# A change to a kernel

A Trainium2 kernel in Tile for eight cores. Each change is traced through the code before it is run; then its result is given, and at the end why.

## The inputs

From the reference program:

~~~python
D_MODEL = 1024
BATCH = 1
SEQ = 2048
DEPTH = 1
D_RNN = D_MODEL
H_R = 16
DH_R = D_RNN // H_R
RG_C = 8.0
CONV_W = 4
D_M = D_MODEL
H_M = 4
DH_M = D_M // H_M
CHUNK = 128
IN_SIZES = [D_RNN, D_RNN, D_M, D_M, D_M, H_M, H_M, D_MODEL, D_MODEL]
D_IN = sum(IN_SIZES)
EPS = 1e-6
kernel_name = "hybrid_rglru_mlstm_gated_block"
_drawn_inputs = setup_float32
def setup_float32(seed: int = 0) -> dict:
    key = jax.random.key(0)
    ks = jax.random.split(key, 24)
    L = DEPTH
    nrm = lambda k, shape, scale: jax.random.normal(k, shape, jnp.float32) * scale
    u = jax.random.uniform(ks[9], (L, D_RNN), jnp.float32, minval=0.9, maxval=0.999)
    s = u ** (1.0 / RG_C)
    rg_lambda = jnp.log(s) - jnp.log1p(-s)
    ml_b_f = jnp.broadcast_to(jnp.linspace(3.0, 6.0, H_M, dtype=jnp.float32), (L, H_M)) + nrm(ks[16], (L, H_M), 0.01)
    return {
        "x": nrm(ks[0], (BATCH, SEQ, D_MODEL), 1.0),
        "g_pre": 1.0 + nrm(ks[1], (L, D_MODEL), 0.05),
        "w_in": nrm(ks[2], (L, D_MODEL, D_IN), D_MODEL ** -0.5),
        "rg_conv_w": nrm(ks[3], (L, CONV_W, D_RNN), CONV_W ** -0.5),
        "rg_conv_b": nrm(ks[4], (L, D_RNN), 0.02),
        "rg_w_a": nrm(ks[5], (L, H_R, DH_R, DH_R), DH_R ** -0.5),
        "rg_b_a": nrm(ks[6], (L, D_RNN), 0.02),
        "rg_w_x": nrm(ks[7], (L, H_R, DH_R, DH_R), DH_R ** -0.5),
        "rg_b_x": nrm(ks[8], (L, D_RNN), 0.02),
        "rg_lambda": rg_lambda,
        "ml_conv_w": nrm(ks[10], (L, CONV_W, D_M), CONV_W ** -0.5),
        "ml_conv_b": nrm(ks[11], (L, D_M), 0.02),
        "ml_w_q": nrm(ks[12], (L, H_M, DH_M, DH_M), DH_M ** -0.5),
        "ml_w_k": nrm(ks[13], (L, H_M, DH_M, DH_M), DH_M ** -0.5),
        "ml_w_v": nrm(ks[14], (L, H_M, DH_M, DH_M), DH_M ** -0.5),
        "ml_b_i": nrm(ks[15], (L, H_M), 0.1),
        "ml_b_f": ml_b_f,
        "ml_norm_g": 1.0 + nrm(ks[17], (L, D_M), 0.05),
        "ml_skip": 1.0 + nrm(ks[18], (L, D_M), 0.05),
        "w_branch_r": nrm(ks[19], (L, D_RNN, D_MODEL), D_RNN ** -0.5),
        "w_branch_m": nrm(ks[20], (L, D_M, D_MODEL), D_M ** -0.5),
        "w_out": nrm(ks[21], (L, D_MODEL, D_MODEL), D_MODEL ** -0.5),
        "g_post": 1.0 + nrm(ks[22], (L, D_MODEL), 0.05),
    }
def setup_float32(seed=0):
    import zlib
    import numpy as np
    out = dict(_drawn_inputs(seed))
    spreads = {}
    factors = {'rg_b_a': 54.384,
     'rg_b_x': 48.522,
     'ml_conv_b': 3.142,
     'ml_b_i': 64.0,
     'ml_skip': 3.763,
     'ml_norm_g': 4.118}
    for name, (base, spread) in spreads.items():
        noise = np.random.default_rng([zlib.crc32(name.encode()), seed]).standard_normal(out[name].shape)
        drawn = base * np.exp(spread * noise) if base else spread * noise
        out[name] = __import__('jax').numpy.asarray(drawn.astype(out[name].dtype))
    for name, factor in factors.items():
        out[name] = (out[name] * factor).astype(out[name].dtype)
    return out
def setup_inputs():
    return {k: jnp.asarray(v).astype(jnp.bfloat16) for k, v in setup_float32(0).items()}
~~~

## The kernel

This version passes the check below.

~~~python
import contextlib
import ml_dtypes
import numpy as np
from concourse import bass, mybir
from concourse.libnrt import PhysicalAddress, get_dma_mask_from_physical, logical_to_physical_core_id
HEADS = ("core_b", "hbm")
def input_shard_spec():
    vec = (None, HEADS)
    return {
        "rg_conv_w": (None, None, HEADS),
        "rg_conv_b": vec,
        "rg_w_a": (None, HEADS, None, None),
        "rg_b_a": vec,
        "rg_w_x": (None, HEADS, None, None),
        "rg_b_x": vec,
        "rg_lambda": vec,
        "ml_conv_w": (None, None, HEADS),
        "ml_conv_b": vec,
        "ml_w_q": (None, HEADS, None, None),
        "ml_w_k": (None, HEADS, None, None),
        "ml_w_v": (None, HEADS, None, None),
        "ml_norm_g": vec,
        "ml_skip": vec,
    }
EPS = 1e-6
G8 = [list(range(8))]
def kernel(tc, ins, outs):
    nc = tc.nc
    bf, f32 = mybir.dt.bfloat16, mybir.dt.float32
    ACT = mybir.ActivationFunctionType
    OP = mybir.AluOpType
    AX = mybir.AxisListType
    out = outs[0]
    pid = nc.sync.partition_id()
    half = pid // 4
    head = pid % 4
    eye = np.eye(128, dtype=np.float32)
    tri = np.triu(np.ones((128, 128), np.float32))
    cons_np = np.concatenate([eye, tri, np.ones((128, 128), np.float32)], axis=1)
    fl = np.zeros((8, 128, 8), np.float32)
    for r in range(8):
        fl[r, :, 0] = r // 4
        fl[r, :, 1 + r % 4] = 1.0
    cons_d = nc.inline_tensor(cons_np, name="cons_tab")
    consb_d = nc.inline_tensor(np.concatenate([eye, tri], axis=1).astype(ml_dtypes.bfloat16), name="consb_tab")
    flag_d = nc.inline_tensor(fl.reshape(8 * 128, 8), name="flag_tab")
    x = ins["x"]
    w_in = ins["w_in"]
    def wseg(off, n):
        return w_in[0, :, bass.ds(off, n)].rearrange("(k p) c -> p k c", p=128)
    with contextlib.ExitStack() as es:
        P = es.enter_context(tc.sbuf_pool(name="per", bufs=1))
        wk = es.enter_context(tc.sbuf_pool(name="wk", bufs=2))
        ps = es.enter_context(tc.psum_pool(name="ps", bufs=4))
        pf = es.enter_context(tc.psum_pool(name="pf", bufs=2))
        pt = es.enter_context(tc.psum_pool(name="pt", bufs=2))
        def T(shape, dt, name, tag=None):
            return P.tile(shape, dt, name=name, tag=tag or name)
        def mmps(name="mm"):
            return ps.tile([128, 512], f32, name=name, tag="mm")
        def flps(name="fl"):
            return pf.tile([128, 512], f32, name=name, tag="fl")
        consb = T([128, 256], bf, "consb")
        nc.scalar.dma_start(out=consb[:], in_=consb_d[:, :])
        idb, trib = consb[:, 0:128], consb[:, 128:256]
        grow = T([8, 128], bf, "grow")
        nc.scalar.dma_start(out=grow[:], in_=ins["g_pre"][0, :].rearrange("(k p) -> k p", p=128))
        w_if8 = T([128, 8, 8], bf, "w_if8")
        nc.scalar.dma_start(out=w_if8[:], in_=w_in[0, :, 5120:5128].rearrange("(k p) c -> p k c", p=128))
        bif8 = T([128, 2, 4], bf, "bif8")
        nc.scalar.dma_start(out=bif8[:, 0, :], in_=ins["ml_b_i"][0, :].partition_broadcast(128))
        nc.scalar.dma_start(out=bif8[:, 1, :], in_=ins["ml_b_f"][0, :].partition_broadcast(128))
        xall = T([128, 8, 1024], bf, "xall", "b16c")
        xh = T([16, 1024], bf, "xh", "kw")
        flag = T([128, 8], f32, "flag")
        w_o = T([128, 8, 258], bf, "w_o", "wB")
        w_mx = T([128, 8, 256], bf, "w_mx", "wA")
        w_rx = T([128, 8, 256], bf, "w_rx", "wC")
        def load_x(i):
            nc.sync.dma_start(out=xall[:, i, :], in_=x[0, bass.ds(half * 1024 + i * 128, 128), :])
        for i in range(3):
            load_x(i)
        nc.sync.dma_start(out=flag[:], in_=flag_d[bass.ds(pid * 128, 128), :])
        nc.sync.dma_start(out=w_o[:, :, 0:256], in_=wseg(4096 + head * 256, 256))
        load_x(3)
        nc.sync.dma_start(out=xh[:], in_=x[0, bass.ds(half * 1008, 16), :])
        nc.sync.dma_start(out=w_rx[:], in_=wseg(head * 256, 256))
        for i in range(4, 8):
            load_x(i)
        prow = T([15, 256], bf, "prow")
        nc.sync.dma_start(out=prow[0:4, :], in_=ins["rg_conv_w"][0, :, :])
        nc.sync.dma_start(out=prow[4:8, :], in_=ins["ml_conv_w"][0, :, :])
        for r, n in enumerate(["rg_conv_b", "rg_b_a", "rg_b_x", "rg_lambda", "ml_conv_b", "ml_norm_g", "ml_skip"]):
            nc.sync.dma_start(out=prow[8 + r:9 + r, :], in_=ins[n][:, :])
        xo = T([128, 2, 1024], bf, "xo")
        for t in range(2):
            nc.sync.dma_start(out=xo[:, t, :], in_=x[0, bass.ds(t * 1024 + pid * 128, 128), :])
        cons = T([128, 384], f32, "cons")
        nc.sync.dma_start(out=cons[:], in_=cons_d[:, :])
        nc.sync.dma_start(out=w_mx[:], in_=wseg(2048 + head * 256, 256))
        w_qkv = {}
        for n in ("ml_w_k", "ml_w_v", "ml_w_q"):
            w_qkv[n] = T([128, 2, 256], bf, n)
            nc.sync.dma_start(out=w_qkv[n][:], in_=ins[n][0, 0, :, :].rearrange("(k p) e -> p k e", p=128))
        w_ga = T([128, 2, 2, 128], bf, "w_ga")
        nc.vector.memset(w_ga[:], 0.0)
        for g, n in enumerate(("rg_w_a", "rg_w_x")):
            for b in range(2):
                nc.sync.dma_start(out=w_ga[b * 64:(b + 1) * 64, g, :, b * 64:(b + 1) * 64], in_=ins[n][0, b::2, :, :].rearrange("m i j -> i m j"))
        w_rz = T([128, 8, 256], bf, "w_rz", "wC")
        nc.sync.dma_start(out=w_rz[:], in_=wseg(1024 + head * 256, 256))
        w_g = []
        for gi in range(2):
            w = T([128, 8, 1024], bf, "w_g%d" % gi, "big%d" % gi)
            for k in range(0, 8, 4):
                nc.sync.dma_start(out=w[:, k:k + 4, :], in_=w_in[0, k * 128:(k + 4) * 128, 5128 + gi * 1024:6152 + gi * 1024].rearrange("(k p) c -> p k c", p=128))
            w_g.append(w)
        w_mz = T([128, 8, 256], bf, "w_mz", "wB")
        nc.sync.dma_start(out=w_mz[:], in_=wseg(3072 + head * 256, 256))
        def load_big(n, tag):
            w = T([128, 8, 1024], bf, n, tag)
            for k in range(0, 8, 4):
                nc.sync.dma_start(out=w[:, k:k + 4, :], in_=ins[n][0, k * 128:(k + 4) * 128, :].rearrange("(k p) c -> p k c", p=128))
            return w
        idf, tri_f, ones_f = cons[:, 0:128], cons[:, 128:256], cons[:, 256:384]
        nbig = T([128, 1], f32, "nbig")
        nc.vector.memset(nbig[:], -1e30)
        mhalf = T([128, 4], f32, "mhalf")
        nc.vector.memset(mhalf[:], -0.5)
        gt = pt.tile([128, 8], bf, name="gt", tag="tr")
        nc.tensor.transpose(out=gt[:], in_=grow[:], identity=idb[0:8, 0:8])
        warm = flps("warm")
        for _ in range(18):
            nc.tensor.matmul(warm[:, 0:256], lhsT=idb, rhs=consb[:], start=True, stop=True)
        gcol = T([128, 8], f32, "gcol")
        nc.vector.tensor_copy(gcol[:], gt[:])
        xT = T([128, 8, 1024], bf, "xT", "b16a")
        xTh = T([128, 8, 3], bf, "xTh")
        xTo = T([128, 8, 256], bf, "xTo")
        junk = T([128, 1024], bf, "junk", "q1")
        def norm_T(src, n, dst, scale_extra=None, cols=slice(0, 128)):
            ss = wk.tile([128, 1], f32, name="ss", tag="ss", bufs=4)
            xs = wk.tile([128, 1024], bf, name="xs", tag="xs", bufs=3)
            nc.scalar.activation(junk[:n, :], src, ACT.Square, scale=1.0 / 32, accum_out=ss[:n, :])
            rs = wk.tile([128, 1], f32, name="rs", tag="rs", bufs=4)
            nc.gpsimd.tensor_scalar(ss[:n, :], ss[:n, :], EPS, None, OP.add)
            nc.gpsimd.tensor_tensor(rs[:n, :], ss[:n, :], mhalf[:n, 0:1], OP.pow)
            if scale_extra is None:
                nc.vector.tensor_scalar(xs[:n, :], src, rs[:n, :], None, OP.mult)
            else:
                nc.vector.tensor_scalar(xs[:n, :], src, rs[:n, :], scale_extra, OP.mult, OP.mult)
            tp = pt.tile([128, 8, 128], bf, name="tp", tag="tr")
            for k in range(8):
                nc.tensor.transpose(out=tp[:, k, 0:n], in_=xs[:n, k * 128:(k + 1) * 128], identity=idb[:n, :n])
            w = cols.stop - cols.start
            nc.vector.tensor_tensor(dst, tp[:, :, cols], gcol[:].unsqueeze(2).to_broadcast([128, 8, w]), OP.mult)
        wsel = wk.tile([128, 8, 2, 4], f32, name="wsel", tag="wsel", bufs=1)
        bif = T([128, 2], f32, "bif")
        to = T([128, 8, 256], bf, "to")
        pre = T([128, 2, 8], f32, "pre")
        def ogate(i):
            p = mmps()
            for k in range(8):
                nc.tensor.matmul(p[:, 0:258], lhsT=xT[:, k, i * 128:(i + 1) * 128], rhs=w_o[:, k, :], start=(k == 0), stop=(k == 7))
            nc.scalar.activation(to[:, i, :], p[:, 0:256], ACT.Tanh, scale=0.5)
            nc.vector.tensor_copy(pre[:, :, i], p[:, 256:258])
        par = T([128, 32], f32, "par")
        parv = par[:].rearrange("p (m r) -> p m r", m=2)
        def pv(mt, r):
            return par[:, mt * 16 + r:mt * 16 + r + 1]
        def diags(row, name, scale):
            dg = T([128, 2, 4, 128], bf, name, name)
            for mt in range(2):
                for wi in range(4):
                    scale(dg[:, mt, wi, :], idb, pv(mt, row + wi))
            return dg
        def proj(w, nh, mt, get=flps):
            p = get()
            for k in range(8):
                nc.tensor.matmul(p[:], lhsT=w[:, k, mt * 128:(mt + 1) * 128], rhs=xT[:, k, nh * 512:(nh + 1) * 512], start=(k == 0), stop=(k == 7))
            return p
        def proj_halo(w, dst, o=0):
            for mt in range(2):
                p = flps()
                for k in range(8):
                    nc.tensor.matmul(p[:, 0:3], lhsT=w[:, k, mt * 128:(mt + 1) * 128], rhs=xTh[:, k, :], start=(k == 0), stop=(k == 7))
                nc.vector.tensor_copy(dst[:, mt, o:o + 3], p[:, 0:3])
        def conv_in(w, d, nh, cp, o=0):
            for mt in range(2):
                p = proj(w, nh, mt)
                cp(d[:, mt, o + 3 + nh * 512:o + 3 + (nh + 1) * 512], p[:])
        rx = T([128, 2, 1028], bf, "rx", "rx")
        mx = T([128, 2, 1028], bf, "mx", "mx")
        def log_sig(dst, src, n):
            t_ = wk.tile([128, 10], f32, name="lab", tag="lab")
            nc.scalar.activation(t_[:, 0:n], src, ACT.Abs)
            nc.scalar.activation(t_[:, 0:n], t_[:, 0:n], ACT.Exp, scale=-1.0)
            nc.scalar.activation(t_[:, 0:n], t_[:, 0:n], ACT.Ln, bias=1.0)
            nc.vector.tensor_scalar(dst, src, 0.0, None, OP.min)
            nc.vector.tensor_tensor(dst, dst, t_[:, 0:n], OP.subtract)
        rg2 = T([128, 4, 2, 1024], bf, "rg2", "b16b")
        u, iu, hs = rg2[:, 0], rg2[:, 1], rg2[:, 2]
        y_r = rg2[:, 3].rearrange("p m (s j) -> p (m s j)", j=128).rearrange("p (s m j) -> p s m j", s=8, m=2)
        rg1 = T([128, 4, 2, 1024], bf, "rg1", "b16c")
        aa = rg1[:, 0:2].rearrange("p a m j -> p (a m j)").bitcast(f32).rearrange("p (m j) -> p m j", m=2)
        b2, sz_r = rg1[:, 2], rg1[:, 3]
        tmp2 = rg1[:, 3].rearrange("p m (b j) -> p (m b) j", b=2)
        def conv_r(mt, nh):
            sl = slice(nh * 512, (nh + 1) * 512)
            acc = aa[:, mt, sl]
            t1, t3 = tmp2[:, 2 * mt, :], tmp2[:, 2 * mt + 1, :]
            tap = lambda wi: rx[:, mt, nh * 512 + wi + 1:nh * 512 + wi + 513]
            nc.gpsimd.tensor_tensor(t1, tap(1), pv(mt, 1).to_broadcast([128, 512]), OP.mult)
            nc.scalar.mul(t3, tap(3), pv(mt, 3))
            nc.vector.tensor_scalar(acc, tap(0), pv(mt, 0), pv(mt, 8), OP.mult, OP.add)
            nc.vector.scalar_tensor_tensor(acc, tap(2), pv(mt, 2), acc, OP.mult, OP.add)
            nc.gpsimd.tensor_tensor(t1, t1, t3, OP.add)
            nc.vector.tensor_tensor(u[:, mt, sl], acc, t1, OP.add)
        hba = T([128, 2, 2], f32, "hba")
        s4 = T([128, 3, 2], f32, "s4")
        def rg_gate(mt, nh):
            sl = slice(nh * 512, (nh + 1) * 512)
            pa = mmps()
            nc.tensor.matmul(pa[:], lhsT=w_ga[:, 0, mt, :], rhs=u[:, mt, sl], start=True, stop=True)
            px = mmps()
            nc.tensor.matmul(px[:], lhsT=w_ga[:, 1, mt, :], rhs=u[:, mt, sl], start=True, stop=True)
            tr = wk.tile([128, 512], f32, name="tr", tag="trr")
            tc.keep_in_program_order(nc.scalar.activation(tr[:], pa[:], ACT.Tanh, bias=hba[:, mt, 0:1], scale=0.5))
            tc.keep_in_program_order(nc.scalar.activation(px[:], px[:], ACT.Tanh, bias=hba[:, mt, 1:2], scale=0.5))
            tc.keep_in_program_order(nc.scalar.activation(pa[:], tr[:], ACT.Tanh, bias=s4[:, 2, mt:mt + 1], scale=s4[:, 2, mt:mt + 1]))
            tc.keep_in_program_order(nc.scalar.activation(aa[:, mt, sl], tr[:], ACT.Exp, bias=s4[:, 0, mt:mt + 1], scale=s4[:, 0, mt:mt + 1]))
            a2 = wk.tile([128, 512], bf, name="a2", tag="a2")
            nc.gpsimd.tensor_tensor(a2[:], aa[:, mt, sl], aa[:, mt, sl], OP.mult)
            nc.vector.scalar_tensor_tensor(iu[:, mt, sl], px[:], 1.0, u[:, mt, sl], OP.add, OP.mult)
            nc.vector.scalar_tensor_tensor(b2[:, mt, sl], a2[:], 1.0, pa[:], OP.add, OP.mult)
        with tc.manual_schedule(engines={mybir.EngineType.Pool}):
          for i in range(10):
              if i < 8:
                  norm_T(xall[:, i, :], 128, xT[:, :, i * 128:(i + 1) * 128])
              else:
                  norm_T(xo[:, i - 8, :], 128, xTo[:, :, (i - 8) * 128:(i - 7) * 128])
              if i == 1:
                  nc.vector.tensor_tensor(wsel[:].rearrange("p k t h -> p (k t) h"), w_if8[:].rearrange("p k (t h) -> p (k t) h", t=2), flag[:, 1:5].unsqueeze(1).to_broadcast([128, 16, 4]), OP.mult)
                  with nc.allow_low_precision(reason="one-hot selection"):
                      nc.vector.tensor_reduce(w_o[:, :, 256:258], wsel[:], AX.X, OP.add)
              if i >= 2:
                  ogate(i - 2)
              if i == 3:
                  norm_T(xh[:], 16, xTh[:], scale_extra=flag[0:16, 0:1], cols=slice(13, 16))
              if i == 4:
                  conv_in(w_rx, rx, 0, nc.scalar.copy, 1)
                  proj_halo(w_rx, rx, 1)
              if i == 5:
                  pp = pt.tile([128, 32], bf, name="pp", tag="tr")
                  for mt in range(2):
                      nc.tensor.transpose(out=pp[:, mt * 16:mt * 16 + 15], in_=prow[:, mt * 128:(mt + 1) * 128], identity=idb[0:15, 0:15])
                  nc.vector.tensor_copy(parv[:, :, 0:15], pp[:].rearrange("p (m r) -> p m r", m=2)[:, :, 0:15])
                  nc.vector.tensor_scalar(hba[:], parv[:, :, 9:11], 0.5, None, OP.mult)
                  dg_m = diags(4, "dg_m", nc.scalar.mul)
          conv_in(w_rx, rx, 1, nc.scalar.copy, 1)
        wt = {}
        for n in ("ml_w_k", "ml_w_q"):
            tp = pt.tile([128, 2, 256], bf, name="wtp", tag="tr")
            for ek in range(2):
                for ik in range(2):
                    nc.tensor.transpose(out=tp[:, ek, ik * 128:(ik + 1) * 128], in_=w_qkv[n][:, ik, ek * 128:(ek + 1) * 128], identity=idb)
            wt[n] = wk.tile([128, 2, 256], bf, name="wt", tag="t512")
            nc.vector.tensor_copy(wt[n][:], tp[:])
        pa_ = flps()
        for ik in range(2):
            for ek in range(2):
                nc.tensor.matmul(pa_[:, ik * 256:(ik + 1) * 256], lhsT=wt["ml_w_q"][:, ek, ik * 128:(ik + 1) * 128], rhs=wt["ml_w_k"][:, ek, :], start=(ek == 0), stop=(ek == 1))
        aqk = T([128, 2, 256], bf, "aqk")
        nc.vector.tensor_scalar(aqk[:].rearrange("p k e -> p (k e)"), pa_[:], 1.0 / 16, None, OP.mult)
        bsel = wk.tile([128, 2, 4], f32, name="bsel", tag="bsel", bufs=1)
        nc.vector.tensor_tensor(bsel[:], bif8[:], flag[:, 1:5].unsqueeze(1).to_broadcast([128, 2, 4]), OP.mult)
        nc.vector.tensor_reduce(bif[:], bsel[:], AX.X, OP.add)
        nc.vector.tensor_scalar(pre[:, 0, :], pre[:, 0, :], bif[:, 0:1], None, OP.add)
        lsrc = T([128, 10], f32, "lsrc")
        nc.vector.tensor_copy(lsrc[:, 8:10], parv[:, :, 11])
        nc.vector.tensor_scalar(lsrc[:, 0:8], pre[:, 1, :], bif[:, 1:2], None, OP.add)
        lf = T([128, 10], f32, "lf")
        log_sig(lf[:], lsrc[:], 10)
        for j, m in enumerate((4.0, 8.0, -4.0)):
            nc.vector.tensor_scalar(s4[:, j, :], lf[:, 8:10], m, None, OP.mult)
        for nh in range(2):
            for mt in range(2):
                conv_r(mt, nh)
        fp = pt.tile([128, 512], f32, name="fp", tag="tr")
        nc.tensor.matmul(fp[:, 0:8], lhsT=tri_f, rhs=lf[:, 0:8], start=True, stop=True)
        nc.tensor.matmul(fp[:, 8:16], lhsT=ones_f, rhs=lf[:, 0:8], start=True, stop=True)
        fs = T([128, 16], f32, "fs")
        nc.vector.tensor_copy(fs[:], fp[:, 0:16])
        cum = T([128, 8], f32, "cum")
        nc.vector.tensor_tensor_scan(cum[:], fs[:, 8:16], nbig[:].to_broadcast([128, 8]), 0.0, OP.add, OP.max)
        F = T([128, 8], f32, "F")
        nc.vector.tensor_tensor(F[:], cum[:], fs[:, 8:16], OP.subtract)
        nc.vector.tensor_tensor(F[:], F[:], fs[:, 0:8], OP.add)
        g = T([128, 8], f32, "g")
        nc.vector.tensor_tensor(g[:], pre[:, 0, :], F[:], OP.subtract)
        L = T([128, 1024], f32, "L")
        for nh in range(2):
            gb = pt.tile([128, 512], f32, name="gb", tag="tr")
            for c in range(4):
                nc.tensor.matmul(gb[:, c * 128:(c + 1) * 128], lhsT=g[:, nh * 4 + c:nh * 4 + c + 1].to_broadcast([128, 128]), rhs=idf, start=True, stop=True)
            nc.vector.tensor_tensor_scan(L[:, nh * 512:(nh + 1) * 512], gb[:], nbig[:].to_broadcast([128, 512]), -1e30 if nh == 0 else L[:, 511:512], OP.max, OP.max)
        Lend = T([128, 8], f32, "Lend")
        nc.vector.tensor_copy(Lend[:], L[:].rearrange("p (c j) -> p c j", j=128)[:, :, 127])
        sc = T([128, 2], f32, "sc")
        nc.vector.tensor_tensor(sc[:, 0:1], cum[:, 7:8], L[:, 1023:1024], OP.add)
        nc.vector.tensor_scalar(sc[:, 1:2], L[:, 1023:1024], 0.0, cum[:, 7:8], OP.max, OP.add)
        scr = T([128, 8, 2], f32, "scr")
        with tc.collective(replica_groups=G8, shared_outs=[scr[:]], sems=1) as cc:
            n = cc.remote_dma_broadcast_einops(scr[:], sc[:], remote_sem=cc.sems[0], repeat="R p f -> S p R f")
            cc.wait_inc(cc.sems[0], n, acquire=[scr[:]])
        wg = T([128, 8], f32, "wg")
        nc.vector.tensor_tensor(wg[:], g[:], Lend[:], OP.subtract)
        dec = T([128, 8], f32, "dec")
        nc.vector.tensor_tensor(dec[:, 1:8], Lend[:, 0:7], Lend[:, 1:8], OP.subtract)
        for nh in range(2):
            conv_in(w_mx, mx, nh, nc.vector.tensor_copy)
        proj_halo(w_mx, mx)
        for nh in range(2):
            for mt in range(2):
                rg_gate(mt, nh)
        tc.keep_in_program_order(nc.scalar.activation(wg[:], wg[:], ACT.Exp))
        tc.keep_in_program_order(nc.scalar.activation(dec[:, 1:8], dec[:, 1:8], ACT.Exp))
        c2 = T([128, 2, 1024], bf, "c2", "c2")
        for nh in range(2):
            for mt in range(2):
                p = mmps()
                for wi in range(4):
                    nc.tensor.matmul(p[:], lhsT=dg_m[:, mt, wi, :], rhs=mx[:, mt, nh * 512 + wi:nh * 512 + wi + 512], start=(wi == 0), stop=(wi == 3))
                tc.keep_in_program_order(nc.scalar.activation(c2[:, mt, nh * 512:(nh + 1) * 512], p[:], ACT.Silu, bias=pv(mt, 12)))
        headv = nc.vector.partition_id() % 4
        kw = T([128, 8, 256], bf, "kw", "kw")
        va = T([128, 8, 257], bf, "va")
        nc.vector.memset(va[:, :, 256:257], 1.0)
        Cst = T([128, 8, 2, 257], bf, "Cst")
        def kv(c):
            ct = pt.tile([128, 256], bf, name="ct", tag="tr")
            for k in range(2):
                nc.tensor.transpose(out=ct[:, k * 128:(k + 1) * 128], in_=c2[:, k, c * 128:(c + 1) * 128], identity=idb)
            pk = mmps()
            for k in range(2):
                nc.tensor.matmul(pk[:, 0:256], lhsT=mx[:, k, 3 + c * 128:3 + (c + 1) * 128], rhs=w_qkv["ml_w_v"][:, k, :], start=(k == 0), stop=(k == 1))
            nc.scalar.mul(kw[:, c, :], ct[:], wg[:, c:c + 1])
            nc.scalar.copy(va[:, c, 0:256], pk[:, 0:256])
        def state(c):
            for d in range(2):
                st = mmps("st")
                nc.tensor.matmul(st[:, 0:257], lhsT=kw[:, c, d * 128:(d + 1) * 128], rhs=va[:, c, :], start=True, stop=True)
                if c == 0:
                    nc.vector.tensor_copy(Cst[:, 0, d, :], st[:, 0:257])
                else:
                    nc.vector.scalar_tensor_tensor(Cst[:, c, d, :], Cst[:, c - 1, d, :], dec[:, c:c + 1], st[:, 0:257], OP.mult, OP.add)
        def decay_tables():
            sin = T([128, 2], f32, "sin")
            nc.vector.tensor_scalar(sin[:], scr[:, bass.ds(headv, 1), :].rearrange("p a b -> p (a b)"), flag[:, 0:1], None, OP.mult)
            nc.vector.tensor_scalar(L[:], L[:], sin[:, 1:2], None, OP.max)
            M = L
            enm = T([128, 8], f32, "enm")
            for c in range(8):
                nc.sync.dma_start(out=enm[:, c:c + 1], in_=M[0:1, c * 128:(c + 1) * 128])
            W = T([128, 8, 128], bf, "W", "dg_m")
            EE = rg2[:, 0]
            E1, E2 = EE[:, 0], EE[:, 1]
            nc.vector.memset(E1[:, 0:128], 0.0)
            D1 = rg2[:, 3].rearrange("p m j -> p (m j)").bitcast(f32).rearrange("p (c j) -> p c j", j=128)
            D2 = rg1[:, 3].rearrange("p m j -> p (m j)").bitcast(f32).rearrange("p (c j) -> p c j", j=128)
            Mv = M[:].rearrange("p (c j) -> p c j", j=128)
            nc.gpsimd.tensor_tensor(D1, Mv, g[:].unsqueeze(2).to_broadcast([128, 8, 128]), OP.subtract)
            nc.gpsimd.tensor_tensor(D2[:, 1:8, :], Mv[:, 1:8, :], Lend[:, 0:7].unsqueeze(2).to_broadcast([128, 7, 128]), OP.subtract)
            tc.keep_in_program_order(nc.scalar.activation(W[:], D1, ACT.Exp, scale=-1.0))
            tc.keep_in_program_order(nc.scalar.activation(E1[:, 128:1024].rearrange("p (c j) -> p c j", j=128), D2[:, 1:8, :], ACT.Exp, scale=-1.0))
            tc.keep_in_program_order(nc.scalar.activation(E2, M[:], ACT.Exp, bias=sin[:, 0:1], scale=-1.0))
            nc.vector.tensor_tensor(enm[:], enm[:], F[:], OP.add)
            tc.keep_in_program_order(nc.scalar.activation(enm[:], enm[:], ACT.Exp, scale=-1.0))
            nc.vector.tensor_tensor(W[:], W[:], trib.unsqueeze(1).to_broadcast([128, 8, 128]), OP.min)
            return enm, W, E1, E2
        tg = T([128, 2, 2, 1024], bf, "tg")
        def gate(t, gi, e):
            p = flps()
            for k in range(8):
                nc.tensor.matmul(p[:], lhsT=xTo[:, k, t * 128:(t + 1) * 128], rhs=w_g[gi][:, k, e * 512:(e + 1) * 512], start=(k == 0), stop=(k == 7))
            tc.keep_in_program_order(nc.scalar.activation(tg[:, t, gi, e * 512:(e + 1) * 512], p[:], ACT.Tanh, scale=0.5))
        def gates(t, gi):
            for e in range(2):
                gate(t, gi, e)
        kv(0)
        kv(1)
        for c in range(8):
            state(c)
            if c + 2 < 8:
                kv(c + 2)
            if c == 2:
                gates(0, 0)
        Crv = T([128, 8, 514], bf, "Crv", "Crv")
        with tc.collective(replica_groups=G8, shared_outs=[Crv[:]], sems=1) as cc:
            n = cc.remote_dma_broadcast_einops(Crv[:], Cst[:, 7, :, :].rearrange("p d e -> p (d e)"), remote_sem=cc.sems[0], repeat="R p f -> S p R f")
            cc.wait_inc(cc.sems[0], n, acquire=[Crv[:]])
        qT = T([128, 2, 1024], bf, "qT")
        q1 = T([128, 2, 1024], bf, "q1")
        q2 = T([128, 2, 1024], bf, "q2")
        def qk(nh):
            sl = slice(nh * 512, (nh + 1) * 512)
            for mt in range(2):
                p = mmps()
                for k in range(2):
                    nc.tensor.matmul(p[:], lhsT=aqk[:, k, mt * 128:(mt + 1) * 128], rhs=c2[:, k, sl], start=(k == 0), stop=(k == 1))
                nc.vector.tensor_copy(qT[:, mt, sl], p[:])
        def q12(nh):
            sl = slice(nh * 512, (nh + 1) * 512)
            for mt in range(2):
                nc.vector.tensor_tensor(q1[:, mt, sl], qT[:, mt, sl], E1[:, sl], OP.mult)
                nc.vector.tensor_tensor(q2[:, mt, sl], qT[:, mt, sl], E2[:, sl], OP.mult)
        enm, W, E1, E2 = decay_tables()
        gates(0, 1)
        tc.keep_in_program_order(nc.scalar.activation(b2[:], b2[:], ACT.Sqrt, scale=0.25))
        with tc.manual_schedule(engines={mybir.EngineType.DVE, mybir.EngineType.PE}):
            qk(0)
            qk(1)
            q12(0)
            q12(1)
            for mt in range(2):
                tc.keep_in_program_order(nc.vector.tensor_tensor(iu[:, mt, :], b2[:, mt, :], iu[:, mt, :], OP.mult))
            bb = iu
            hend = T([128, 2], f32, "hend")
            for mt in range(2):
                nc.vector.tensor_tensor_scan(hs[:, mt, :], aa[:, mt, :], bb[:, mt, :], 0.0, OP.mult, OP.add)
                nc.vector.tensor_copy(hend[:, mt:mt + 1], hs[:, mt, 1023:1024])
            hrv = T([128, 8, 2], f32, "hrv")
            with tc.collective(replica_groups=G8, shared_outs=[hrv[:]], sems=1) as cc:
                n = cc.remote_dma_broadcast_einops(hrv[:], hend[:], remote_sem=cc.sems[0], repeat="R p f -> S p R f")
                cc.wait_inc(cc.sems[0], n, acquire=[hrv[:]])
            def zgate(w, s):
                for nh in range(2):
                    for mt in range(2):
                        p = proj(w, nh, mt)
                        tc.keep_in_program_order(nc.scalar.activation(s[:, mt, nh * 512:(nh + 1) * 512], p[:], ACT.Silu))
            zgate(w_rz, sz_r)
            skc = T([128, 2, 1024], bf, "skc", "rx")
            for mt in range(2):
                nc.vector.tensor_scalar(skc[:, mt, :], c2[:, mt, :], pv(mt, 14), None, OP.mult)
            hin = T([128, 2], f32, "hin")
            nc.vector.tensor_scalar(hin[:], hrv[:, bass.ds(headv, 1), :].rearrange("p a b -> p (a b)"), flag[:, 0:1], None, OP.mult)
            for mt in range(2):
                nc.vector.tensor_tensor_scan(hs[:, mt, :], aa[:, mt, :], bb[:, mt, :], hin[:, mt:mt + 1], OP.mult, OP.add)
                nc.vector.tensor_tensor(y_r[:, :, mt, :], hs[:, mt, :].rearrange("p (s j) -> p s j", j=128), sz_r[:, mt, :].rearrange("p (s j) -> p s j", j=128), OP.mult)
            ya_r = T([128, 8, 2, 128], bf, "ya_r")
            with tc.collective(replica_groups=G8, shared_outs=[ya_r[:]], sems=1) as cc:
                n = cc.remote_dma_broadcast_einops(ya_r[:].rearrange("p s m j -> p s (m j)"), y_r.rearrange("p s m j -> p s (m j)"), remote_sem=cc.sems[0], rearrange="R p S f -> S p R f")
                cc.wait_inc(cc.sems[0], n, acquire=[ya_r[:]])
            sz_m = T([128, 2, 1024], bf, "sz_m", "mx")
            zgate(w_mz, sz_m)
            w_br_r = load_big("w_branch_r", "b16a")
            w_br_m = load_big("w_branch_m", "b16c")
            w_out = load_big("w_out", "b16b")
            Cin = T([128, 2, 257], bf, "Cin")
            nc.vector.tensor_scalar(Cin[:].rearrange("p d e -> p (d e)"), Crv[:, bass.ds(headv, 1), :].rearrange("p a b -> p (a b)"), flag[:, 0:1], None, OP.mult)
            PT = T([128, 8, 128], bf, "PT", "dg_r")
            z = to
            mv = T([128, 8, 2], f32, "mv")
            den = T([128, 8], f32, "rd")
            rstd = T([128, 8], f32, "rstd")
            y_m = T([128, 8, 2, 128], bf, "y_m", "c2")
            for hf in range(2):
                p = mmps()
                for cc_ in range(4):
                    c = hf * 4 + cc_
                    cs = slice(c * 128, (c + 1) * 128)
                    for k in range(2):
                        nc.tensor.matmul(p[:, cc_ * 128:(cc_ + 1) * 128], lhsT=c2[:, k, cs], rhs=qT[:, k, cs], start=(k == 0), stop=(k == 1))
                nc.vector.tensor_tensor(PT[:, hf * 4:(hf + 1) * 4, :].rearrange("p c j -> p (c j)"), W[:, hf * 4:(hf + 1) * 4, :].rearrange("p c j -> p (c j)"), p[:], OP.mult)
            def chunk_mm(c):
                cs = slice(c * 128, (c + 1) * 128)
                p = mmps()
                nc.tensor.matmul(p[:, 0:257], lhsT=PT[:, c, :], rhs=va[:, c, :], start=True, stop=False)
                if c:
                    for d in range(2):
                        nc.tensor.matmul(p[:, 0:257], lhsT=q1[:, d, cs], rhs=Cst[:, c - 1, d, :], start=False, stop=False)
                for d in range(2):
                    nc.tensor.matmul(p[:, 0:257], lhsT=q2[:, d, cs], rhs=Cin[:, d, :], start=False, stop=(d == 1))
                return p
            def chunk_ew(c, p):
                nc.vector.scalar_tensor_tensor(z[:, c, :], to[:, c, :], 1.0, p[:, 0:256], OP.add, OP.mult)
                dm = wk.tile([128, 1], f32, name="dm", tag="dm")
                nc.vector.tensor_scalar(dm[:], p[:, 256:257], enm[:, c:c + 1], None, OP.max)
                bs = wk.tile([128, 6], f32, name="bs", tag="bs")
                nc.vector.bn_stats(bs[:], z[:, c, :])
                nc.vector.scalar_tensor_tensor(den[:, c:c + 1], p[:, 256:257], -1.0, dm[:], OP.mult, OP.max)
                nc.vector.bn_aggr(mv[:, c, :], bs[:])
                if c % 2:
                    h2 = slice(c - 1, c + 1)
                    nc.vector.tensor_tensor(rstd[:, h2], den[:, h2], den[:, h2], OP.mult)
                    nc.vector.scalar_tensor_tensor(rstd[:, h2], rstd[:, h2], 4.0 * EPS, mv[:, h2, 1], OP.mult, OP.add)
                    nc.gpsimd.tensor_tensor(rstd[:, h2], rstd[:, h2], mhalf[:, 0:2], OP.pow)
            def hnorm(hf):
                tps = [pt.tile([128, 512], bf, name="htp%d" % m, tag="tr") for m in range(2)]
                for cc_ in range(4):
                    c = hf * 4 + cc_
                    hn = wk.tile([128, 256], bf, name="hn", tag="hn", bufs=4)
                    nc.vector.tensor_scalar(hn[:], z[:, c, :], mv[:, c, 0:1], rstd[:, c:c + 1], OP.subtract, OP.mult)
                    for mt in range(2):
                        nc.tensor.transpose(out=tps[mt][:, cc_ * 128:(cc_ + 1) * 128], in_=hn[:, mt * 128:(mt + 1) * 128], identity=idb)
                return tps
            def yout(hf, tps):
                hsl = slice(hf * 4, hf * 4 + 4)
                sl = slice(hf * 512, (hf + 1) * 512)
                yms = []
                for mt in range(2):
                    ym1 = wk.tile([128, 512], bf, name="ym1", tag="t512")
                    nc.vector.scalar_tensor_tensor(ym1[:], tps[mt][:], pv(mt, 13), skc[:, mt, sl], OP.mult, OP.add)
                    yms.append(ym1)
                for mt in range(2):
                    nc.vector.tensor_tensor(y_m[:, hsl, mt, :], yms[mt][:].rearrange("p (s j) -> p s j", j=128), sz_m[:, mt, sl].rearrange("p (s j) -> p s j", j=128), OP.mult)
            cp = {}
            def run(mms, ews):
                for c in mms:
                    cp[c] = chunk_mm(c)
                for c in ews:
                    chunk_ew(c, cp.pop(c))
            run((0, 1, 2, 3), (0, 1))
            gate(1, 0, 0)
            run((4, 5), (2, 3))
            run((6, 7), (4, 5))
            gate(1, 0, 1)
            tp0 = hnorm(0)
            run((), (6, 7))
            gate(1, 1, 0)
            yout(0, tp0)
            gate(1, 1, 1)
            yout(1, hnorm(1))
        ya_m = T([128, 8, 2, 128], bf, "ya_m")
        with tc.collective(replica_groups=G8, shared_outs=[ya_m[:]], sems=1) as cc:
            n = cc.remote_dma_broadcast_einops(ya_m[:].rearrange("p s m j -> p s (m j)"), y_m[:].rearrange("p s m j -> p s (m j)"), remote_sem=cc.sems[0], rearrange="R p S f -> S p R f")
            cc.wait_inc(cc.sems[0], n, acquire=[ya_m[:]])
        gpost = T([128, 1024], bf, "gpost", "dg_r")
        nc.sync.dma_start(out=gpost[:], in_=ins["g_post"][0, :].partition_broadcast(128))
        yy = T([128, 2, 1024], bf, "yy", "wC")
        yT = T([128, 8, 256], bf, "yT", "L")
        fin = T([128, 2, 1024], bf, "fin", "wA")
        frv = [T([128, 7, 1024], bf, "frv%d" % t, "big%d" % t) for t in range(2)]
        def branch(gi, w, ya, t, e, get):
            p = get()
            for kk in range(8):
                nc.tensor.matmul(p[:], lhsT=ya[:, 4 * t + kk // 2, kk % 2, :], rhs=w[:, kk, e * 512:(e + 1) * 512], start=(kk == 0), stop=(kk == 7))
            return p
        def brr(t, e):
            es_ = slice(e * 512, (e + 1) * 512)
            p = branch(0, w_br_r, ya_r, t, e, flps)
            nc.vector.scalar_tensor_tensor(yy[:, t, es_], tg[:, t, 0, es_], 1.0, p[:], OP.add, OP.mult)
        for t, e in ((0, 0), (0, 1), (1, 0)):
            brr(t, e)
        cuts = [[slice(0, 512), slice(512, 1024)], [slice(c, c + 256) for c in range(0, 1024, 256)]]
        with tc.collective(replica_groups=G8, shared_outs=[f[:] for f in frv], sems=7) as cc:
            pin = tc.keep_in_program_order
            def brm(t, e):
                es_ = slice(e * 512, (e + 1) * 512)
                p = branch(1, w_br_m, ya_m, t, e, mmps)
                yg = wk.tile([128, 512], bf, name="yg", tag="t512")
                pin(nc.vector.scalar_tensor_tensor(yg[:], tg[:, t, 1, es_], 1.0, p[:], OP.add, OP.mult))
                pin(nc.vector.tensor_tensor(yy[:, t, es_], yy[:, t, es_], yg[:], OP.add))
                tp = pt.tile([128, 4, 128], bf, name="ytp", tag="tr")
                for j in range(4):
                    nc.tensor.transpose(out=tp[:, j, :], in_=yy[:, t, e * 512 + j * 128:e * 512 + (j + 1) * 128], identity=idb)
                nc.scalar.copy(yT[:, e * 4:(e + 1) * 4, t * 128:(t + 1) * 128], tp[:])
            def outp(t):
                pq = [mmps(), mmps()]
                s2 = wk.tile([128, 2], f32, name="s2", tag="s2")
                pg = []
                for dh in range(2):
                    for e in range(2):
                        for d in range(dh * 4, dh * 4 + 4):
                            nc.tensor.matmul(pq[e][:], lhsT=yT[:, d, t * 128:(t + 1) * 128], rhs=w_out[:, d, e * 512:(e + 1) * 512], start=(d == 0), stop=(d == 7))
                        if dh:
                            jk = wk.tile([128, 512], bf, name="jk", tag="thc")
                            nc.scalar.activation(jk[:], pq[e][:], ACT.Square, scale=1.0 / 32, accum_out=s2[:, e:e + 1])
                            if e:
                                nc.scalar.activation(r2[:], s2[:, 1:2], ACT.Sqrt, bias=s0[:])
                                nc.vector.reciprocal(r2[:], r2[:])
                            else:
                                r2 = wk.tile([128, 1], f32, name="r2", tag="r2")
                                s0 = wk.tile([128, 1], f32, name="s0", tag="s0")
                                nc.vector.tensor_scalar(s0[:], s2[:, 0:1], 4.0 * EPS, None, OP.add)
                            on = wk.tile([128, 512], bf, name="on", tag="a2")
                            nc.vector.tensor_tensor(on[:], pq[e][:], gpost[:, e * 512:(e + 1) * 512], OP.mult)
                            pg.append(on)
                return pg, r2
            def post(t, pg, r2, cs):
                for cut in cs:
                    e, w = cut.start // 512, cut.stop - cut.start
                    tc.keep_in_program_order(nc.vector.scalar_tensor_tensor(fin[:, t, cut], pg[e][:, cut.start % 512:cut.start % 512 + w], r2[:], xo[:, t, cut], OP.mult, OP.add))
            def send(t, nsem):
                for j, cut in enumerate(cuts[t]):
                    w = cut.stop - cut.start
                    fr = frv[t][:].rearrange("p r c -> p (r c)")[:, 7 * cut.start:7 * cut.stop].rearrange("p (r c) -> p r c", r=7)
                    sem = cc.sems[nsem]
                    nsem += 1
                    for arm in tc.SwitchCoreId([mybir.EngineType.Pool], n=512):
                        lg = arm.logical
                        rank = lg % 8
                        node = arm.node_id_4
                        p0 = logical_to_physical_core_id(lg - rank, node, trn_type="TRN2")
                        pa0 = PhysicalAddress.from_phys(p0, node_id=node)
                        mask = get_dma_mask_from_physical(int(arm) % 128, p0)
                        if rank:
                            cc.remote_dma(fr[:, rank - 1, :], fin[:, t, cut], remote_sem=sem, pid=pa0.pnc, routing_id=pa0.rid, dma_engine_mask=mask, local_sem=cc.sems[6])
                            if nsem == 6:
                                cc.wait_inc(cc.sems[6], 6 * bin(mask).count("1"), acquire_for_writing=[fin[:]], block_collective=True)
                        else:
                            if nsem == 1:
                                cc.wait_entry_barrier(synchronizes=[f[:] for f in frv])
                            cc.wait_inc(sem, 80, acquire=[fr])
                    with tc.If(pid == 0):
                        if j == 0:
                            nc.sync.dma_start(out=out[0, t * 1024:t * 1024 + 128, :], in_=fin[:, t, :])
                        nc.sync.dma_start(out=out[0, t * 1024 + 128:(t + 1) * 1024, cut].rearrange("(r p) f -> p r f", p=128), in_=fr)
            brm(0, 0)
            brm(0, 1)
            brr(1, 1)
            o0 = outp(0)
            post(0, *o0, cuts[0][:1])
            brm(1, 0)
            post(0, *o0, cuts[0][1:])
            brm(1, 1)
            send(0, 0)
            post(1, *outp(1), cuts[1])
            send(1, 2)
~~~

## The check

Each version is built for the chip and then run in the instruction-level simulator with its race detector on. The run must end, and the outputs must be finite and agree with the reference within bounds. A version can fail by a data race, a semaphore race, a deadlock, NaN or inf, wrong values, a read of memory that it has not written, or a refusal by the build. The simulator fills memory that was never written with NaN and refuses most reads of bytes that still belong to an earlier tile. Tile gives a tile its slot at its first write; tiles of one tag take their slots in the order in which the code first writes them, while other ready work may be reordered; a deadlock over slots is found when the kernel is built.

## Change 1, to the kernel above

~~~diff
--- before.py
+++ after.py
@@ -520,11 +520,11 @@
                     cp[c] = chunk_mm(c)
                 for c in ews:
                     chunk_ew(c, cp.pop(c))
+            gate(1, 0, 0)
             run((0, 1, 2, 3), (0, 1))
-            gate(1, 0, 0)
+            gate(1, 0, 1)
             run((4, 5), (2, 3))
             run((6, 7), (4, 5))
-            gate(1, 0, 1)
             tp0 = hnorm(0)
             run((), (6, 7))
             gate(1, 1, 0)
@@ -555,42 +555,38 @@
         cuts = [[slice(0, 512), slice(512, 1024)], [slice(c, c + 256) for c in range(0, 1024, 256)]]
         with tc.collective(replica_groups=G8, shared_outs=[f[:] for f in frv], sems=7) as cc:
             pin = tc.keep_in_program_order
-            def brm(t, e):
+            def brm_mm(t, e, p, ks):
+                for kk in ks:
+                    nc.tensor.matmul(p[:], lhsT=ya_m[:, 4 * t + kk // 2, kk % 2, :], rhs=w_br_m[:, kk, e * 512:(e + 1) * 512], start=(kk == 0), stop=(kk == 7))
+            def brm_ew(t, e, p):
                 es_ = slice(e * 512, (e + 1) * 512)
-                p = branch(1, w_br_m, ya_m, t, e, mmps)
                 yg = wk.tile([128, 512], bf, name="yg", tag="t512")
-                pin(nc.vector.scalar_tensor_tensor(yg[:], tg[:, t, 1, es_], 1.0, p[:], OP.add, OP.mult))
-                pin(nc.vector.tensor_tensor(yy[:, t, es_], yy[:, t, es_], yg[:], OP.add))
+                nc.vector.scalar_tensor_tensor(yg[:], tg[:, t, 1, es_], 1.0, p[:], OP.add, OP.mult)
+                nc.vector.tensor_tensor(yy[:, t, es_], yy[:, t, es_], yg[:], OP.add)
+            def brm_tr(t, e):
                 tp = pt.tile([128, 4, 128], bf, name="ytp", tag="tr")
                 for j in range(4):
                     nc.tensor.transpose(out=tp[:, j, :], in_=yy[:, t, e * 512 + j * 128:e * 512 + (j + 1) * 128], identity=idb)
-                nc.scalar.copy(yT[:, e * 4:(e + 1) * 4, t * 128:(t + 1) * 128], tp[:])
-            def outp(t):
-                pq = [mmps(), mmps()]
-                s2 = wk.tile([128, 2], f32, name="s2", tag="s2")
-                pg = []
-                for dh in range(2):
-                    for e in range(2):
-                        for d in range(dh * 4, dh * 4 + 4):
-                            nc.tensor.matmul(pq[e][:], lhsT=yT[:, d, t * 128:(t + 1) * 128], rhs=w_out[:, d, e * 512:(e + 1) * 512], start=(d == 0), stop=(d == 7))
-                        if dh:
-                            jk = wk.tile([128, 512], bf, name="jk", tag="thc")
-                            nc.scalar.activation(jk[:], pq[e][:], ACT.Square, scale=1.0 / 32, accum_out=s2[:, e:e + 1])
-                            if e:
-                                nc.scalar.activation(r2[:], s2[:, 1:2], ACT.Sqrt, bias=s0[:])
-                                nc.vector.reciprocal(r2[:], r2[:])
-                            else:
-                                r2 = wk.tile([128, 1], f32, name="r2", tag="r2")
-                                s0 = wk.tile([128, 1], f32, name="s0", tag="s0")
-                                nc.vector.tensor_scalar(s0[:], s2[:, 0:1], 4.0 * EPS, None, OP.add)
-                            on = wk.tile([128, 512], bf, name="on", tag="a2")
-                            nc.vector.tensor_tensor(on[:], pq[e][:], gpost[:, e * 512:(e + 1) * 512], OP.mult)
-                            pg.append(on)
-                return pg, r2
+                pin(nc.scalar.copy(yT[:, e * 4:(e + 1) * 4, t * 128:(t + 1) * 128], tp[:]))
+            def outp_mm(t, pq, dh, es_=(0, 1)):
+                for e in es_:
+                    for d in range(dh * 4, dh * 4 + 4):
+                        nc.tensor.matmul(pq[e][:], lhsT=yT[:, d, t * 128:(t + 1) * 128], rhs=w_out[:, d, e * 512:(e + 1) * 512], start=(d == 0), stop=(d == 7))
+            def sq(p, n, acc):
+                jk = wk.tile([128, 512], bf, name="jk", tag="thc")
+                pin(nc.scalar.activation(jk[:, 0:n], p, ACT.Square, scale=1.0 / 32, accum_out=acc))
+            def gp(p, e):
+                on = wk.tile([128, 512], bf, name="on", tag="a2")
+                nc.vector.tensor_tensor(on[:], p, gpost[:, e * 512:(e + 1) * 512], OP.mult)
+                return on
+            def rsq(s2):
+                r2 = wk.tile([128, 1], f32, name="r2", tag="r2")
+                pin(nc.scalar.activation(r2[:], s2[:, 2:3], ACT.Sqrt, bias=s2[:, 3:4]))
+                return r2
             def post(t, pg, r2, cs):
                 for cut in cs:
                     e, w = cut.start // 512, cut.stop - cut.start
-                    tc.keep_in_program_order(nc.vector.scalar_tensor_tensor(fin[:, t, cut], pg[e][:, cut.start % 512:cut.start % 512 + w], r2[:], xo[:, t, cut], OP.mult, OP.add))
+                    pin(nc.vector.scalar_tensor_tensor(fin[:, t, cut], pg[e][:, cut.start % 512:cut.start % 512 + w], r2[:], xo[:, t, cut], OP.mult, OP.add))
             def send(t, nsem):
                 for j, cut in enumerate(cuts[t]):
                     w = cut.stop - cut.start
@@ -614,16 +610,53 @@
                             cc.wait_inc(sem, 80, acquire=[fr])
                     with tc.If(pid == 0):
                         if j == 0:
-                            nc.sync.dma_start(out=out[0, t * 1024:t * 1024 + 128, :], in_=fin[:, t, :])
-                        nc.sync.dma_start(out=out[0, t * 1024 + 128:(t + 1) * 1024, cut].rearrange("(r p) f -> p r f", p=128), in_=fr)
-            brm(0, 0)
-            brm(0, 1)
-            brr(1, 1)
-            o0 = outp(0)
-            post(0, *o0, cuts[0][:1])
-            brm(1, 0)
-            post(0, *o0, cuts[0][1:])
-            brm(1, 1)
-            send(0, 0)
-            post(1, *outp(1), cuts[1])
+                            pin(nc.sync.dma_start(out=out[0, t * 1024:t * 1024 + 128, :], in_=fin[:, t, :]))
+                        pin(nc.sync.dma_start(out=out[0, t * 1024 + 128:(t + 1) * 1024, cut].rearrange("(r p) f -> p r f", p=128), in_=fr))
+            with tc.manual_schedule(engines={mybir.EngineType.DVE, mybir.EngineType.PE}):
+                p = mmps()
+                brm_mm(0, 0, p, range(8))
+                brm_ew(0, 0, p)
+                p = mmps()
+                brm_mm(0, 1, p, range(6))
+                brm_tr(0, 0)
+                brm_mm(0, 1, p, range(6, 8))
+                brm_ew(0, 1, p)
+                p = mmps()
+                brm_mm(1, 0, p, range(6))
+                brm_tr(0, 1)
+                brm_mm(1, 0, p, range(6, 8))
+                brm_ew(1, 0, p)
+                pq = [mmps(), mmps()]
+                s2 = wk.tile([128, 4], f32, name="s2", tag="s2")
+                outp_mm(0, pq, 0)
+                brm_tr(1, 0)
+                outp_mm(0, pq, 1)
+                sq(pq[0][:], 512, s2[:, 0:1])
+                sq(pq[1][:], 512, s2[:, 2:3])
+                nc.vector.tensor_scalar(s2[:, 3:4], s2[:, 0:1], 4.0 * EPS, None, OP.add)
+                pg = [gp(pq[e][:], e) for e in range(2)]
+                r2 = rsq(s2)
+                p = mmps()
+                brm_mm(1, 1, p, range(8))
+                nc.vector.reciprocal(r2[:], r2[:])
+                post(0, pg, r2, cuts[0][:1])
+                brm_ew(1, 1, p)
+                post(0, pg, r2, cuts[0][1:])
+                pq = [mmps(), mmps()]
+                s2 = wk.tile([128, 4], f32, name="s2", tag="s2")
+                outp_mm(1, pq, 0)
+                brm_tr(1, 1)
+                outp_mm(1, pq, 1, (0,))
+                sq(pq[0][:], 512, s2[:, 0:1])
+                for c0 in (0, 256):
+                    for d in range(4, 8):
+                        nc.tensor.matmul(pq[1][:, c0:c0 + 256], lhsT=yT[:, d, 128:256], rhs=w_out[:, d, 512 + c0:768 + c0], start=False, stop=(d == 7))
+                    sq(pq[1][:, c0:c0 + 256], 256, s2[:, 1 + c0 // 256:2 + c0 // 256])
+                pg = [gp(pq[0][:], 0)]
+                nc.vector.scalar_tensor_tensor(s2[:, 3:4], s2[:, 0:1], 4.0 * EPS, s2[:, 1:2], OP.add, OP.add)
+                r2 = rsq(s2)
+                pg.append(gp(pq[1][:], 1))
+                nc.vector.reciprocal(r2[:], r2[:])
+                send(0, 0)
+                post(1, pg, r2, cuts[1])
             send(1, 2)
~~~

### Trace

1. The diff in order.
 - Hunk 1: `gate(1, 0, 0)` moves ahead of `run((0, 1, 2, 3), (0, 1))`, and `gate(1, 0, 1)` moves ahead of `run((4, 5), (2, 3))`. Touches tag "fl" (2 banks), `tg`, `w_g[0]`.
 - Hunk 2a: `brm` is split into `brm_mm`, `brm_ew` and `brm_tr`. Touches tag "mm" (4 banks), "t512" (2), "tr" (2), `yy`, `yT`.
 - Hunk 2b: `outp` is split into `outp_mm`, `sq`, `gp` and `rsq`. `s2` grows from 2 to 4 columns and tag "s0" goes away. Touches "thc", "a2", "r2".
 - Hunk 2c: `post` uses `pin`, same call.
 - Hunk 3: the output DMAs are pinned. The tail `brm(0, 0)` ... `post(1, *outp(1), cuts[1])` is replaced by a `manual_schedule` block over DVE and PE. `send(0, 0)` moves to after the second `rsq`. `brr(1, 1)` is among the removed lines.

2. Hunk 1, slots of "fl". Before the first moved gate, `zgate(w_mz, sz_m)` takes four "fl" tiles, each released by one pinned Silu. The gate's tile needs the third Silu's release; that ACTIVATE depends on `proj` matmuls earlier on PE. The gate's Tanh reads only its bank and writes `tg[:, 1, 0, 0:512]`. Nothing there depends on a chunk. The four "mm" tiles of `run((0, 1, 2, 3), ...)` are on another pool. Chunk 4 needs chunk 0's bank, released by `chunk_ew(0, ...)`, which precedes it on DVE. No cycle.

3. "mm" slots in the new tail, by first write:
 - (0,0) takes slot a, (0,1) b, (1,0) c, `pq[0]` of t=0 d.
 - `pq[1]` of t=0 reuses a, released by `brm_ew(0, 0, p)`, earlier in DVE order.
 - (1,1) reuses b, after `brm_ew(0, 1, p)`.
 - `pq[0]` of t=1 reuses c, after `brm_ew(1, 0, p)`.
 - `pq[1]` of t=1 reuses d, read by `sq(pq[0][:], 512, ...)` and by `gp(pq[e][:], e)`, both earlier.
 Every release precedes its claimant and depends on no later PE instruction. Closed.

4. PE order against DVE and ACT. `brm_tr(0, 0)` needs `brm_ew(0, 0, p)`, which is first on DVE. `outp_mm(0, pq, 0)` reads `yT[:, 0:4, 0:128]`, from the copy after `brm_tr(0, 0)`. `outp_mm(0, pq, 1)` reads d = 4..7, from `brm_tr(0, 1)`. `outp_mm(1, pq, 0)` reads `yT[:, 0:4, 128:256]`, from `brm_tr(1, 0)`. `brm_tr(1, 1)` precedes `outp_mm(1, pq, 1, (0,))`. The third "tr" tile waits for the first pinned copy, which is first among these ACT instructions. All edges point backwards in program order.

5. Small tags. "a2": the third `on` needs `pg[0]` of t=0, last read by `post(0, pg, r2, cuts[0][:1])`; the fourth needs `pg[1]`, last read by `post(0, pg, r2, cuts[0][1:])`. Both stand before the t=1 `gp` calls. "t512": each `yg` is released by the add that follows it. "s2" and "r2" are used twice with 2 buffers. Closed.

6. Does the split sum of squares keep its meaning? For t=0, columns 0 and 2 get the two halves, column 3 = column 0 + 4·EPS, and `rsq` takes sqrt(column 2 + column 3): the old value. For t=1, `sq` writes column 0, then 1 (c0 = 0) and 2 (c0 = 256); column 3 = column 0 + 4·EPS + column 1, and `rsq` adds column 2. All four columns are written before they are read.

7. Does the split of `pq[1]` lose partial sums? `outp_mm(1, pq, 0)` writes all 512 columns with `start=(d == 0)`, so the written bits are set on every column. The `start=False` matmuls on 0:256 and then 256:512 therefore add on the chip; the Trainium skill's PSUM page says a matmul without the first flag adds where the bit is set, and that the last flag has no observable effect. ScalarE's `sq` on columns 0:256 shares the bank with the matmuls on 256:512; Tile orders same-bank accesses of two engines within one tensor, so no collision.

8. `send(0, 0)` is read for order. It sends `fin[:, 0, cut]`, written by the two `post(0, ...)` calls that precede it. `post(1, ...)` writes only `fin[:, 1, ...]`. Semaphores 0 and 1, then 2 to 5, keep their counts of 80; `nsem == 6` is still reached only in `send(1, 2)`. How the builder treats a Pool switch and `tc.If` inside a DVE/PE manual block is not in the printed lines, so nothing rests on it.

9. Who writes each part of `yy` before `brm_ew` adds to it? `brm_ew` runs `nc.vector.tensor_tensor(yy[:, t, es_], yy[:, t, es_], yg[:], OP.add)`, a read of `yy`. The only other writer is `brr`, through `scalar_tensor_tensor(yy[:, t, es_], tg[:, t, 0, es_], ...)`.
 - (0,0), (0,1) and (1,0) come from `for t, e in ((0, 0), (0, 1), (1, 0)): brr(t, e)`, unchanged above the hunk.
 - (1,1) came from the line `brr(1, 1)` after `brm(0, 1)`. That line is removed.
 Could it have moved? The added block runs `brm_mm`, `brm_ew`, `brm_tr`, `outp_mm`, `sq`, `gp`, `rsq`, `post` and `send`; no line of it calls `brr`. Both hunk 1 (520,11 to 520,11) and the start of hunk 2 (555 to 555) leave line numbers equal, so nothing was added between them, and the loop still lists three pairs.

10. Following `brm_ew(1, 1, p)`: it reads `yy[:, 1, 512:1024]`, bytes 3072 to 4095 of each partition of `yy`, before anything wrote them under that name. `yy` has tag "wC" in a pool with `bufs=1`, shared with `w_rx` and then `w_rz`. `w_rz` is [128, 8, 256] bf16, 4096 bytes per partition, the same size. The bytes therefore still hold `w_rz` rows k = 6 and 7. The simulator refuses most reads of bytes that still belong to an earlier tile. No schedule avoids it, since no producer exists. Without a refusal, the r-branch would be missing from that quarter of the result, giving wrong values.

11. Weighing. Slots, PE/DVE order, written bits and semaphores close in steps 2 to 8; the unprinted builder treatment of the switch stays open there. The missing `brr(1, 1)` is certain on every core and every schedule. `yy` as a tile has writes, so a build-time complaint is less likely than the run stopping at the add inside `brm_ew(1, 1, p)`. The forecast is a refused read of another tile's bytes.

Verdict before the run: it reads memory that it has not written, or goes out of bounds (chance of passing: 2 in 100).

### Result

The version read memory that it had not written, or went out of bounds.

~~~text
concourse.bass_interp.WorkerFailure: Worker process crashed during simulation: 1 (exit code 1), 2 (exit code 1), 3 (exit code 1), 4 (exit code 1), 5 (exit code 1), 6 (exit code 1), 7 (exit code 1), 8 (exit code 1)
Worker 1 raised RuntimeError: Attempt to read data for sbuf tensor yy_1382 (id: 161) accessed memory that's potentially conflicting with
- w_rz_166 (line 58, id: 23)
(The other workers' errors are in this exception's `raised`, and on stderr.)
~~~

## Why change 1 failed

Another version passed the same check. Against the failing version:

~~~diff
--- before.py
+++ after.py
@@ -550,7 +550,7 @@
             es_ = slice(e * 512, (e + 1) * 512)
             p = branch(0, w_br_r, ya_r, t, e, flps)
             nc.vector.scalar_tensor_tensor(yy[:, t, es_], tg[:, t, 0, es_], 1.0, p[:], OP.add, OP.mult)
-        for t, e in ((0, 0), (0, 1), (1, 0)):
+        for t, e in ((0, 0), (0, 1), (1, 0), (1, 1)):
             brr(t, e)
         cuts = [[slice(0, 512), slice(512, 1024)], [slice(c, c + 256) for c in range(0, 1024, 256)]]
         with tc.collective(replica_groups=G8, shared_outs=[f[:] for f in frv], sems=7) as cc:
@@ -642,20 +642,25 @@
                 post(0, pg, r2, cuts[0][:1])
                 brm_ew(1, 1, p)
                 post(0, pg, r2, cuts[0][1:])
-                pq = [mmps(), mmps()]
+                pa, pb, pc = mmps(), mmps(), flps()
                 s2 = wk.tile([128, 4], f32, name="s2", tag="s2")
-                outp_mm(1, pq, 0)
+                cols = ((pa, 0, 512), (pb, 512, 256), (pc, 768, 256))
+                def part(p, c0, n, ds):
+                    for d in ds:
+                        nc.tensor.matmul(p[:, 0:n], lhsT=yT[:, d, 128:256], rhs=w_out[:, d, c0:c0 + n], start=(d == 0), stop=(d == 7))
+                for q in cols:
+                    part(*q, range(4))
                 brm_tr(1, 1)
-                outp_mm(1, pq, 1, (0,))
-                sq(pq[0][:], 512, s2[:, 0:1])
-                for c0 in (0, 256):
-                    for d in range(4, 8):
-                        nc.tensor.matmul(pq[1][:, c0:c0 + 256], lhsT=yT[:, d, 128:256], rhs=w_out[:, d, 512 + c0:768 + c0], start=False, stop=(d == 7))
-                    sq(pq[1][:, c0:c0 + 256], 256, s2[:, 1 + c0 // 256:2 + c0 // 256])
-                pg = [gp(pq[0][:], 0)]
+                for j, q in enumerate(cols):
+                    part(*q, range(4, 8))
+                    sq(q[0][:, 0:q[2]], q[2], s2[:, j:j + 1])
+                pg = [gp(pa[:], 0)]
                 nc.vector.scalar_tensor_tensor(s2[:, 3:4], s2[:, 0:1], 4.0 * EPS, s2[:, 1:2], OP.add, OP.add)
                 r2 = rsq(s2)
-                pg.append(gp(pq[1][:], 1))
+                on = wk.tile([128, 512], bf, name="on", tag="a2")
+                for p, c0 in ((pb, 0), (pc, 256)):
+                    nc.vector.tensor_tensor(on[:, c0:c0 + 256], p[:, 0:256], gpost[:, 512 + c0:768 + c0], OP.mult)
+                pg.append(on)
                 nc.vector.reciprocal(r2[:], r2[:])
                 send(0, 0)
                 post(1, pg, r2, cuts[1])
~~~

The change deletes the line `brr(1, 1)` from the tail, and nothing replaces it: the loop above still reads `for t, e in ((0, 0), (0, 1), (1, 0)):`. `brr` is the only writer of `yy` that does not read `yy` first. So `brm_ew(1, 1, p)` executes `nc.vector.tensor_tensor(yy[:, t, es_], yy[:, t, es_], yg[:], OP.add)` on `yy[:, 1, 512:1024]`, a quarter that no instruction has written.

`yy` has tag "wC" in a pool with `bufs=1`. The tag's previous tile, `w_rz`, is also 4096 bytes per partition, so bytes 3072 to 4095 still belong to its k = 6 and 7. The message names this pair, `yy_1382` and `w_rz_166`. The deciding rule is the checker's: most reads of bytes that still belong to an earlier tile are refused, and this `tensor_tensor` read is one of them.

The repair's first hunk adds `(1, 1)` to the loop. That restores the missing term `(tg + 1) * p` of the r branch, so it cures the fault. The second hunk moves the last columns into separate banks.

A chip would be harmed too, by the code: the add would take old `w_rz` weights in place of the r-branch term, giving wrong values in the second row tile's columns 512 to 1023 before `w_out` (not run).

The trace in hindsight. The forecast was right. Step 9 decided it by asking who writes each quarter of `yy` and finding that no line calls `brr(1, 1)`; step 10 recounted the bytes correctly and named `w_rz`, the tile in the message.

A statement in step 10 is false. Step 10: "the r-branch would be missing from that quarter of the result". The term would be replaced by `w_rz` values, and since `w_out` mixes all of `yy`, all 1024 columns of the t = 1 rows would be wrong, not a quarter.

Step 8 left the builder's treatment of the Pool switch inside the manual block open; the passing version keeps `send(0, 0)` there, so building and simulating it is settled.

To carry over. When a helper is split and its call sequence rewritten by hand, list every call of the old sequence and find each in the new one, above all the call that first writes a quarter of a tile which a later line updates in place.
